# A change to a kernel

A Trainium2 kernel in raw Bass. Each change is traced through the code before it is run; then its result is given, and at the end why.

## The inputs

From the reference program:

~~~python
D_MODEL = 1024
BATCH = 1
SEQ = 512
DEPTH = 4
DEC_BATCH = 8
DEC_SEQ = 1
PAST_LEN = 2048
PAGE_SIZE = 128
N_MIXERS = 3
N_NSA = (DEPTH + 2) // 3
N_RWKV = (DEPTH + 1) // 3
N_CONV = DEPTH // 3
HEAD_DIM = 64
N_HEADS = D_MODEL // HEAD_DIM
N_KV_HEADS = 4
GROUP = N_HEADS // N_KV_HEADS
KV_W = N_KV_HEADS * HEAD_DIM
CMP_LEN = 32
CMP_STRIDE = 16
CMP_RATIO = CMP_LEN // CMP_STRIDE
CMP_HIDDEN = 2 * HEAD_DIM
SEL_BLOCK = 64
N_SEL = 16
WINDOW = 512
Q_BLOCK = 32
ROPE_THETA = 10000.0
NSA_IN = N_HEADS * HEAD_DIM + 6 * KV_W + 3 * N_HEADS
RWKV_HEAD = 64
RWKV_HEADS = D_MODEL // RWKV_HEAD
DECAY_LORA = 64
AAA_LORA = 64
GATE_LORA = 128
GN_EPS = RWKV_HEAD * 1e-5
CONV_W = 31
D_FF = -(-8 * D_MODEL // (3 * 256)) * 256
RMS_EPS = 1e-6
LN_EPS = 1e-5
kernel_name = 'hybrid_nsa_rwkv7_conformer_step'
~~~

The reference program's inputs, by name, type and shape:

~~~text
x_prompt: float32 [1, 512, 1024]
x_sample: float32 [8, 1, 1024]
cache_nsa: float32 [2, 160, 128, 4, 4, 64]
cache_nsa_win: float32 [2, 8, 512, 2, 4, 64]
state_rwkv_wkv: float32 [1, 8, 16, 64, 64]
state_rwkv_shift: float32 [1, 8, 1024]
state_conv: float32 [1, 8, 30, 1024]
page_table: int32 [8, 16]
norms: float32 [4, 2, 1024]
ffn_w_gu: float32 [4, 1024, 5632]
ffn_w_down: float32 [4, 2816, 1024]
nsa_w_in: float32 [2, 1024, 2608]
nsa_q_norm: float32 [2, 64]
nsa_k_norm: float32 [2, 3, 64]
nsa_cmp_pe: float32 [2, 2, 32, 64]
nsa_cmp_w1: float32 [2, 2, 32, 64, 128]
nsa_cmp_w2: float32 [2, 2, 128, 64]
nsa_w_out: float32 [2, 1024, 1024]
rwkv_mix: float32 [1, 6, 1024]
rwkv_w_rkv: float32 [1, 3, 1024, 1024]
rwkv_w0: float32 [1, 1024]
rwkv_w1: float32 [1, 1024, 64]
rwkv_w2: float32 [1, 64, 1024]
rwkv_a0: float32 [1, 1024]
rwkv_a1: float32 [1, 1024, 64]
rwkv_a2: float32 [1, 64, 1024]
rwkv_g1: float32 [1, 1024, 128]
rwkv_g2: float32 [1, 128, 1024]
rwkv_k_k: float32 [1, 1024]
rwkv_k_a: float32 [1, 1024]
rwkv_r_k: float32 [1, 16, 64]
rwkv_ln_w: float32 [1, 1024]
rwkv_ln_b: float32 [1, 1024]
rwkv_w_out: float32 [1, 1024, 1024]
conv_w_pw1: float32 [1, 1024, 2048]
conv_b_pw1: float32 [1, 2048]
conv_w_dw: float32 [1, 31, 1024]
conv_b_dw: float32 [1, 1024]
conv_ln_w: float32 [1, 1024]
conv_ln_b: float32 [1, 1024]
conv_w_pw2: float32 [1, 1024, 1024]
conv_b_pw2: float32 [1, 1024]
~~~

## The kernel

This version passes the check below. Parts that the changes do not touch are left out, as marked.

~~~python
from contextlib import ExitStack
import concourse.bass as bass
from concourse import mybir
import numpy as np
F32 = mybir.dt.float32
F32R = mybir.dt.float32r
I32 = mybir.dt.int32
ALU = mybir.AluOpType
ACT = mybir.ActivationFunctionType
AXX = mybir.AxisListType.X
P = 128
D = 1024
KC = D // P
SEQ = 512
NB = 8
T = SEQ + NB
HALF = T // 2
# ... lines 18 to 20 left out
HD = 64
NH = 16
NG = 4
KVW = NG * HD
PROJ = D + 6 * KVW + 3 * NH
PAST = 2048
PAGE = 128
NPAGE = PAST // PAGE
# ... lines 29 to 35 left out
        self.sem = sem
        self.base = 0
    def at(self, n):
        return self.base + n
    def close(self, n):
        self.base += n
class Core:
    def __init__(self, nc, ctx, io):
        self.nc, self.ctx, self.io = nc, ctx, io
        self.signals, self.kept, self.idle = {}, {}, []
        self.uid = 0
    def sig(self, name, pool_dma=False):
        found = self.kept if pool_dma else self.signals
        if name not in found:
            if self.idle and not pool_dma:
                found[name] = self.idle.pop()
            else:
                self.uid += 1
                found[name] = Signal(self.ctx.enter_context(self.nc.semaphore(f"{name}_{self.uid}")))
        return found[name]
# ... lines 56 to 61 left out
    def link(self, ins):
        self.n += 1
        ins.then_inc(self.done.sem, 1)
        self.eng.wait_ge(self.done.sem, self.done.at(self.n))
    def close(self):
        self.done.close(self.n)
def tiles(core, stage):
    nc = core.nc
    def sb(name, shape, dt=F32):
        core.uid += 1
        return stage.enter_context(nc.sbuf_tensor(f"{name}_{core.uid}", shape, dt))
    def ps(name, shape, dt=F32):
        core.uid += 1
        return stage.enter_context(nc.psum_tensor(f"{name}_{core.uid}", shape, dt))
    return sb, ps
# ... lines 77 to 79 left out
        mm = pe.matmul(ps[:, a, 0:HALF], core.ones[:, :], core.ssq[:, a * HALF:(a + 1) * HALF], start=True, stop=True)
# ... lines 81 to 129 left out
class SplitWeights:
    def __init__(self, core, sb, name, kn, width=P, raw=None, used=None, per=1):
# ... lines 132 to 141 left out
    def cut_hi(self, act, kn, n0, j=0, step=0, width=P):
# ... lines 143 to 147 left out
    def cut_lo(self, eng, kn, n0, j=0, step=0, width=P):
# ... lines 149 to 152 left out
    def products(self, pe, out, src_hi, src_lo, k0, kn, first, last, n0, j=0, step=0,
# ... lines 154 to 156 left out
        for a in range(2):
            cols = slice(a * HALF, (a + 1) * HALF)
# ... lines 159 to 166 left out
    def close(self, n):
        for u in range(2):
            self.raw_in[u].close(16 * ((n + 1 - u) // 2))
        for s in (self.hi_ready, self.lo_ready) + ((self.used,) if self.per == 1 else ()):
            s.close(n)
# ... lines 172 to 183 left out
        sb, ps = tiles(core, stage)
# ... lines 185 to 323 left out
def linear_pe(core, pe, slots, src, acc, n, first, K=KC):
# ... lines 325 to 346 left out
def split_linear_pe(core, pe, w, hi, lo, acc, n, n0=0):
# ... lines 348 to 352 left out
def split_linear_dve(core, dve, w, acc, n, n0=0, bias=None):
# ... lines 354 to 370 left out
def conv_stage(core, _):
    nc, io = core.nc, core.io
# ... lines 373 to 385 left out
    with ExitStack() as stage:
        sb, ps = tiles(core, stage)
        sq = sb("sq", [P, KC, T])
# ... lines 389 to 455 left out
        def _(act):
# ... lines 457 to 461 left out
            for c in range(KC):
                w.cut_hi(act, KC, 2 * c + 2)
                act.wait_ge(gsc_ready.sem, gsc_ready.at(c + 1))
                act.activation(gate[c % 2][:, :], gate[c % 2][:, :], ACT.Sigmoid,
                               bias=par[:, B_GATE, c:c + 1]).then_inc(sig_ready.sem, 1)
# ... lines 467 to 593 left out
MIX = ["k_k", "k_a", "r_k", "ln_w", "ln_b", "w0", "a0", "mix0", "mix1", "mix2", "mix3", "mix4", "mix5"]
def rwkv_project(core, stage, r, k, v, s, a, par):
    nc, io = core.nc, core.io
# ... lines 597 to 602 left out
    with ExitStack() as inner:
        sb, ps = tiles(core, inner)
# ... lines 605 to 611 left out
        up = [sb("up_w", [64, D]), sb("up_a", [64, D]), sb("up_g", [P, D])]
        low = [sb("low_w", [64, T]), sb("low_a", [64, T]), sb("low_g", [P, T])]
# ... lines 614 to 658 left out
        def _(act):
# ... lines 660 to 668 left out
            for n in range(3 * KC):
# ... lines 670 to 674 left out
                if m < 2:
                    bias = par[:, MIX.index(("w0", "a0")[m]), c:c + 1]
# ... lines 677 to 714 left out
def rwkv_prepare(core, stage, r, kk, k, v, s, a, wc, par):
    nc, io = core.nc, core.io
    names = ("kk_ready", "kksq_ready", "nsum_ready", "norm_ready", "inv_ready", "bc_ready", "kkn_ready", "cs_ready",
             "dcs_ready", "exp_ready", "exp_used", "rk_ready", "dot_ready", "bonus_ready")
    sg = {n: core.sig("rwkv_" + n) for n in names}
    const_in, stored = core.sig("rwkv_const_in"), core.sig("rwkv_bonus_stored")
    with ExitStack() as inner:
        sb, ps = tiles(core, inner)
# ... lines 723 to 727 left out
        sq = [sb(f"sq{u}", [P, T]) for u in range(2)]
# ... lines 729 to 855 left out
def rwkv_sample(core, stage, r, kk, k, v, s, a):
    nc, io = core.nc, core.io
    tr_ready, tok_ready = core.sig("rws_tr_ready"), core.sig("rws_tok_ready")
    spilled, vec_in, state_in = core.sig("rws_spilled"), core.sig("rws_vec_in"), core.sig("rws_state_in")
# ... lines 860 to 862 left out
    with ExitStack() as inner:
        sb, ps = tiles(core, inner)
        tok = sb("tok", [NB, 6, D])
        vec = sb("vec", [P, 6, HD])
        S = sb("S", [P, HD, HD])
# ... lines 868 to 874 left out
        R, W, K, V, KK, B = range(6)
# ... lines 876 to 944 left out
    nc, io = core.nc, core.io
# ... lines 946 to 949 left out
    sg = {n: core.sig("rwc_" + n) for n in names}
# ... lines 951 to 959 left out
        sb, ps = tiles(core, inner)
# ... lines 961 to 970 left out
        bank = ps("bank", [P, 8, 512])
        A_BANK, U_BANK, X_BANK, Y_BANK = 6, 0, 2, 3
        block = inner.enter_context(nc.Block())
        def at(name, n):
            return sg[name].sem, sg[name].at(n)
# ... lines 976 to 1188 left out
def rwkv_finish(core, stage, y, par):
    nc, io = core.nc, core.io
    names = ("mean_ready", "yc_ready", "sq_ready", "var_ready", "std_ready", "inv_ready", "bc_ready", "n_ready",
             "ln_ready", "bonus_done", "z_full", "z_hi", "z_ready")
    sg = {n: core.sig("rwf_" + n) for n in names}
    in_, bonus_in, lin_used = core.sig("rwf_in"), core.sig("rwf_bonus_in"), core.sig("lin_used")
    with ExitStack() as inner:
        sb, ps = tiles(core, inner)
# ... lines 1197 to 1200 left out
        sq = [sb(f"sq{u}", [P, T]) for u in range(2)]
# ... lines 1202 to 1305 left out
def rwkv_stage(core, _):
    with ExitStack() as stage:
        sb, _ps = tiles(core, stage)
# ... lines 1309 to 1321 left out
HG = NH // NG
CMP_LP = 16
SEG = 16
NSEG_P = SEQ // SEG
NC_P = NSEG_P - 1
NSEG_S = PAST // SEG
NC_S = NSEG_S - 1
NSLC = PAST // HD + 1
NSEL = 16
Q_COL, KV_COL, GATE_COL = 0, D, D + 6 * KVW
NWT = 4
NK = NPAGE + NWT
PGC = 2 * NG * 8 * 8
# ... lines 1335 to 1337 left out
    nc, io = core.nc, core.io
# ... lines 1339 to 1348 left out
        sb, ps = tiles(core, inner)
# ... lines 1350 to 1356 left out
        bank = ps("bank", [P, 8, 512])
# ... lines 1358 to 1467 left out
def nsa_heads(core, j, proj, qnT, qrT, kT, qblk, oT):
    nc, io = core.nc, core.io
    names = ("gain", "sq", "ss", "rt", "kd", "rope", "inv", "krope", "tr", "tr_done")
    sg = {n: core.sig("nsh_" + n) for n in names}
    in_, stored = core.sig("nsh_in"), core.sig("nsh_stored")
    NTT = NT + 1
    with ExitStack() as inner:
        sb, ps = tiles(core, inner)
        cos, sin = sb("cos", [P, NTT, HD]), sb("sin", [P, NTT, HD])
        gq, gk = sb("gq", [P, HD]), sb("gk", [P, 2, HD])
        sq = [core.hT[:].rearrange("p k t -> p (k t)")[:, 24 * HD * u:24 * HD * (u + 1)].rearrange("p (h d) -> p h d", d=HD)
              for u in range(2)]
        ss = [sb(f"ss{u}", [P, 24]) for u in range(2)]
# ... lines 1481 to 1485 left out
        bank = ps("bank", [P, 8, 512])
# ... lines 1487 to 1520 left out
        def _(pe):
# ... lines 1522 to 1540 left out
            for i in range(2):
                for c in range(8):
                    gp, n = c // HG, c % HG
# ... lines 1544 to 1554 left out
        def _(act):
            def squares(t):
                n = rows_of(t)
                if t >= 2:
                    act.wait_ge(sg["ss"].sem, sg["ss"].at(t - 1))
                act.activation(sq[t % 2][0:n, 0:NH], q_of(t), ACT.Square)
                act.activation(sq[t % 2][0:n, NH:24].rearrange("p (a g) d -> p a g d", a=2), k_of(t), ACT.Square
                               ).then_inc(sg["sq"].sem, 1)
            squares(0)
            for t in range(NTT):
# ... lines 1565 to 1567 left out
                act.wait_ge(sg["ss"].sem, sg["ss"].at(t + 1))
                act.activation(ss[t % 2][0:n, :], ss[t % 2][0:n, :], ACT.Sqrt, bias=core.col("eps_rms")[0:n],
                               scale=1.0 / HD).then_inc(sg["rt"].sem, 1)
# ... lines 1571 to 1582 left out
        half = HD // 2
        @block.gpsimd
        def _(pool):
            chain = Chain(core, pool, "pool_chain")
            for i in range(2):
                pool.memset(qblk[i][:], 0.0).then_inc(sg["gain"].sem, 1)
# ... lines 1589 to 1618 left out
        def _(dve):
# ... lines 1620 to 1623 left out
            def sums(t):
                n = rows_of(t)
                dve.wait_ge(sg["sq"].sem, sg["sq"].at(t + 1))
                dve.tensor_reduce(ss[t % 2][0:n, :], sq[t % 2][0:n], AXX, ALU.add).then_inc(sg["ss"].sem, 1)
            sums(0)
            for t in range(NTT):
# ... lines 1630 to 1636 left out
                dve.wait_ge(sg["rt"].sem, sg["rt"].at(t + 1))
# ... lines 1638 to 1658 left out
def nsa_compress_prompt(core, j, w1, w2, pe_emb, bias, g0, kcT, vc):
    nc, io = core.nc, core.io
    names = ("b", "b_done", "tr", "tr_done", "h", "h_done", "o", "v_done", "sq", "ss", "rt", "kn", "t", "t_done")
    sg = {n: core.sig("ncp_" + n) for n in names}
    in_ = core.sig("ncp_in")
    with ExitStack() as inner:
        sb, ps = tiles(core, inner)
# ... lines 1666 to 1668 left out
        hid = sb("hid", [P, 2, NG, NC_P])
        kn, sq = sb("kn", [NC_P, NG, HD]), sb("sq", [NC_P, NG, HD])
        kd = core.hT[:].rearrange("p k t -> p (k t)")[0:NC_P, 2048:2048 + 2 * KVW].rearrange(
            "p (g e d) -> p g e d", g=NG, e=2)
        ss = sb("ss", [NC_P, NG])
        bank = ps("bank", [P, 8, 512])
        block = inner.enter_context(nc.Block())
        def at(n, c):
            return sg[n].sem, sg[n].at(c)
# ... lines 1678 to 1683 left out
        def _(pe):
# ... lines 1685 to 1690 left out
            for n in range(64):
                s, g, lp = n // 32, n // 8 % NG, n % 8
# ... lines 1693 to 1698 left out
            for s in range(2):
                for i in range(CMP_LP):
                    r, lp = i // 8, i % 8
# ... lines 1702 to 1704 left out
            pe.wait_ge(*at("h_done", 2))
# ... lines 1706 to 1710 left out
            pe.wait_ge(*at("kn", 1))
# ... lines 1712 to 1717 left out
        def _(act):
            act.wait_ge(*at("b", 1))
            act.activation(bias[:, :], bank[:, 4, 0:2], ACT.Copy).then_inc(sg["b_done"].sem, 1)
            for i in range(4):
                act.wait_ge(*at("tr", i + 1))
                act.activation(segT[:, i // 2, 2 * (i % 2):2 * (i % 2) + 2].rearrange("p g l n -> p (g l n)"),
                               bank[:, i, :], ACT.Copy).then_inc(sg["tr_done"].sem, 1)
            act.wait_ge(*at("b_done", 1))
            for s in range(2):
                act.wait_ge(*at("h", s + 1))
                act.activation(hid[:, s].rearrange("p g n -> p (g n)"), bank[:, 5 + s, 0:NG * NC_P], ACT.Silu,
                               bias=bias[:, s:s + 1]).then_inc(sg["h_done"].sem, 1)
            act.wait_ge(*at("o", 1))
            act.activation(vc[:], bank[0:NC_P, 7, 256:512].rearrange("p (g d) -> p g d", d=HD), ACT.Copy
                           ).then_inc(sg["v_done"].sem, 1)
            act.activation(sq[:], bank[0:NC_P, 7, 0:256].rearrange("p (g d) -> p g d", d=HD), ACT.Square
                           ).then_inc(sg["sq"].sem, 1)
            act.wait_ge(*at("ss", 1))
            act.activation(ss[:], ss[:], ACT.Sqrt, bias=core.col("eps_rms")[0:NC_P], scale=1.0 / HD
                           ).then_inc(sg["rt"].sem, 1)
            act.wait_ge(*at("t", 1))
            act.activation(kcT[:].rearrange("p g n -> p (g n)"), bank[:, 0, 0:NG * NC_P], ACT.Copy
                           ).then_inc(sg["t_done"].sem, 1)
        @block.vector
        def _(dve):
            chain = Chain(core, dve, "dve_chain")
            dve.wait_ge(*at("sq", 1))
            dve.tensor_reduce(ss[:], sq[:], AXX, ALU.add).then_inc(sg["ss"].sem, 1)
            dve.wait_ge(*at("rt", 1))
# ... lines 1747 to 1752 left out
            ins.then_inc(sg["kn"].sem, 1)
# ... lines 1754 to 1762 left out
    nc, io = core.nc, core.io
    names = ("s", "smax", "exp")
    sg = {n: core.sig("nac_" + n) for n in names}
    in_ = core.sig("nac_in")
    with ExitStack() as inner:
        sb, ps = tiles(core, inner)
        madd, mone = sb("madd", [P, NT, NC_P]), sb("mone", [P, NT, NC_P])
        mx, den = [sb(f"mx{u}", [P, 2, HP]) for u in range(2)], [sb(f"den{u}", [P, 2, HP]) for u in range(2)]
        bank = ps("bank", [P, 8, 512])
        block = inner.enter_context(nc.Block())
        def at(n, c):
            return sg[n].sem, sg[n].at(c)
# ... lines 1775 to 1826 left out
        sg[n].close(NT)
    core.end_stage()
def nsa_attend_causal(core, proj, qrT, kT, pc, vc, oT):
# ... lines 1830 to 1836 stand in the diff
    jobs, first_job, last_job = [], [], []
    for u, (t, g, br) in enumerate(units):
        first_job.append(len(jobs))
# ... lines 1840 to 1855 left out
    with ExitStack() as inner:
        sb, ps = tiles(core, inner)
# ... lines 1858 to 1862 left out
        nm = sb("nm", [P, NS])
# ... lines 1864 to 1869 left out
        def at(n, c):
            return sg[n].sem, sg[n].at(c)
# ... lines 1872 to 1875 left out
            if b < 0:
                return bt[0:NC_P, n % 2, :], pcT[u // 2 % 2][0:NC_P, :]
            return bt[:, n % 2, :], prT[n % NPT][:, :]
# ... lines 1879 to 1884 stand in the diff
                t, g, br = units[i // 4]
                e, c = i % 2, 2 * g + i % 4 // 2
                if i >= NS:
                    pe.wait_ge(*at("exp", i - NS + 1))
                d = slice(64 * e, 64 * e + 64)
                pe.matmul(bs[:, i % NS, 0:P * (t + 1)], qrT[d, c, P * t:P * t + P], kT[d, br * NG + g, 0:P * (t + 1)],
                          start=True, stop=True).then_inc(sg["s"].sem, 1)
            def turn(n):
# ... lines 1893 to 1898 left out
                for hh in range(HG):
                    cols = slice(P * (hh % 2 * 2 + hh // 2), P * (hh % 2 * 2 + hh // 2) + P)
# ... lines 1901 to 1930 left out
        def _(act):
            for i, n in order():
                if n is None:
# ... lines 1934 to 1940 left out
                    act.activation(pr[u % NPR][:, hh, 0:P * (t + 1)], bs[:, i % NS, 0:P * (t + 1)], ACT.Exp,
                                   bias=nm[:, i % NS:i % NS + 1], accum_out=den[u % 2][:, hh:hh + 1]
                                   ).then_inc(sg["exp"].sem, 1)
                elif n % 2:
# ... lines 1945 to 1953 left out
                    act.activation(dst, src, ACT.Copy).then_inc(sg["pa"].sem, 1)
        @block.gpsimd
        def _(pool):
# ... lines 1957 to 1960 left out
            for u in range(NU):
# ... lines 1962 to 1964 left out
                pool.tensor_tensor(x, x, coef[u % 2][:, :].rearrange("p (h o) -> p h o", o=1)
                                   .broadcast_to([P, HG, P * (t + 1)]), ALU.mult).then_inc(sg["scaled"].sem, 1)
# ... lines 1967 to 2014 left out
            chain.close()
    in_.close(16)
    total = {"s": 4 * NU, "mask": 4 * NU, "max": 4 * NU, "exp": 4 * NU, "coef": NU, "scaled": NU, "tr": NJ,
# ... lines 2018 to 2023 stand in the diff
        self.pt = sb("pt", [1, NB * NPAGE], I32)
        self.c2s, self.grp = sb("c2s", [NC_S, NSLC]), sb("grp", [P, P])
        self.keep, self.force = sb("keep", [P, NSLC]), sb("force", [P, NSLC])
        self.own = sb("own", [P, NB])
        self.q, self.gate = sb("q", [P, HD]), sb("gate", [P, 3])
def page_loader(pt, src, dst, landed, b, first, end, step=4):
    def load(eng):
        with eng.Fori(first // step, end // step) as p:
            for i in range(step):
                page = eng.value_load(pt[0:1, bass.ds(p * step + i + NPAGE * b, 1)], min_val=0, max_val=src.shape[0] - 1)
# ... lines 2034 to 2042 stand in the diff
    pg_in = [core.sig(f"nss_pg_in{u}") for u in range(2)]
# ... lines 2044 to 2050 stand in the diff
        kcT = sb("kcT", [P, 2, NC_S])
        bh = [ps(f"bh{u}", [P, 512]) for u in range(2)]
        bs, bo, btc = ps("bs", [P, NPAGE // 4, 512]), ps("bo", [P, 512]), ps("btc", [P, 512])
        bt, bc = btc[:, 0:2 * NC_S], btc[:, 2 * NC_S:2 * NC_S + NH]
# ... lines 2055 to 2060 stand in the diff
        def _(sync):
            sync.dma_start(pt[:], io["page_table"]).then_inc(pt_in.sem, 16)
            sync.wait_ge(pt_in.sem, pt_in.at(16))
            for b in range(NB):
                if b >= 2:
# ... lines 2066 to 2072 stand in the diff
            new = io["s_new"].rearrange("(s g) b d -> s (g b) d", g=NG)
            for i in range(4):
                for n in range(HG):
                    pool.dma_start((new_k, new_v)[i % 2][n::HG, i // 2, :], new[i]).then_inc(new_in.sem, 16)
            pool.dma_start(local.q[:], io["s_q"].rearrange("g b (n d) -> (g b n) d", d=HD)).then_inc(new_in.sem, 16)
            pool.dma_start(local.gate[:], io["s_g3"].rearrange("g b (n j) -> (g b n) j", j=3)).then_inc(new_in.sem, 16)
# ... lines 2079 to 2081 left out
            pool.wait_ge(new_in.sem, new_in.at(16 * (4 * HG + 7)))
        @block.tensor
        def _(pe):
            def compress(b):
                pe.wait_ge(*at("h_done", 4 * b + 4))
                if b:
                    pe.wait_ge(*at("v_done", b))
                    pe.wait_ge(*at("kn", b))
# ... lines 2090 to 2094 left out
            def turn(b):
                pe.wait_ge(*at("kn", b + 1))
                if b:
                    pe.wait_ge(*at("t_done", b))
                for gp in range(2):
                    mm = pe.transpose(bt[:, gp * NC_S:(gp + 1) * NC_S], kn[:, 2 * gp:2 * gp + 2, :],
                                      core.ident[0:NC_S, 0:NC_S])
                mm.then_inc(sg["t"].sem, 1)
            def score(b):
                pe.wait_ge(*at("t_done", b + 1))
                if b:
                    pe.wait_ge(*at("c_done", b))
# ... lines 2107 to 2112 stand in the diff
                for q in range(4):
                    s, gp = q // 2, q % 2
# ... lines 2115 to 2130 stand in the diff
                    for g in range(NG):
                        mm = pe.matmul(bs[32 * g:32 * g + 32, q, :].rearrange("p (k n) -> p k n", k=4), qz[:, g, b, :],
                                       pages[u][:, 4 * q:4 * q + 4, PGC + g // 2 * P:PGC + (g // 2 + 1) * P],
                                       start=(b == 0), stop=(b == NB - 1))
                mm.then_inc(sg["sc"].sem, 1)
            for step in (compress, turn, score):
                step(NB - 1)
        @block.scalar
        def _(act):
            def compress(b):
                act.wait_ge(*at("o", b + 1))
                if b:
                    act.wait_ge(*at("ss", b))
                act.activation(sq[:], bo[0:NC_S, 0:256].rearrange("p (g d) -> p g d", d=HD), ACT.Square
                               ).then_inc(sg["sq"].sem, 1)
                act.activation(vcs[:, b, :], bo[0:NC_S, 256:512], ACT.Copy).then_inc(sg["v_done"].sem, 1)
                act.wait_ge(*at("ss", b + 1))
                act.activation(ss[:], ss[:], ACT.Sqrt, bias=core.col("eps_rms")[0:NC_S], scale=1.0 / HD
                               ).then_inc(sg["rt"].sem, 1)
            def turn(b):
                act.wait_ge(*at("t", b + 1))
                act.activation(kcT[:], bt[:, 0:2 * NC_S].rearrange("p (g c) -> p g c", g=2), ACT.Copy
                               ).then_inc(sg["t_done"].sem, 1)
            def score(b):
                act.wait_ge(*at("c", b + 1))
                act.activation(Sc[:, :].rearrange("p (g b n) -> p g b n", g=NG, b=NB)[:, :, b, :],
# ... lines 2157 to 2162 stand in the diff
                    n = 4 * b + q
# ... lines 2164 to 2174 stand in the diff
                step(NB - 1)
        @block.vector
        def _(dve):
            chain = Chain(core, dve, "dve_chain")
            dve.memset(qz[:], 0.0).then_inc(sg["qz"].sem, 1)
            dve.wait_ge(*at("qz", 1))
            for g in range(NG):
                d = slice(64 * (g % 2), 64 * (g % 2) + 64)
# ... lines 2183 to 2189 stand in the diff
                chain.link(dve.reciprocal(ss[:], ss[:]))
                if b:
                    dve.wait_ge(*at("t", b))
                chain.link(dve.tensor_tensor(kn[:], bo[0:NC_S, 0:256].rearrange("p (g d) -> p g d", d=HD),
                                             ss[:].rearrange("p (g o) -> p g o", o=1).broadcast_to([NC_S, NG, HD]),
# ... lines 2195 to 2207 stand in the diff
    names = ("scT", "nmx", "ecmp", "p", "pT", "pT_done", "blk", "blk_done", "grp", "win", "nm", "masked", "exp", "e",
# ... lines 2209 to 2221 stand in the diff
        wV.append(wkf[:, NK * P + NPAGE * KVW:NK * P + NK * KVW].rearrange("p (k n) -> p k n", n=KVW))
        pc, pT = sb("pc", [P, NC_S]), sb("pT", [NC_S, 2, P])
        small = sb("small", [P, 20])
        den = sb("den", [P, 5])
# ... lines 2226 to 2232 stand in the diff
        fin, fin2 = sb("fin", [P, HD]), sb("fin2", [P, 2, HD])
        probT = wkf[:, 0:NK * P].rearrange("p (k n) -> p k n", n=P)
        bank = ps("bank", [P, 8, 512])
        block = inner.enter_context(nc.Block())
        NMX, DEN_C, R_C, SN, M, EN, DEN, RD, NM, WN = (slice(0, 1), slice(1, 2), slice(2, 3), slice(3, 5), slice(5, 7),
                                                       slice(7, 9), slice(9, 11), slice(11, 13), slice(13, 15), slice(15, 17))
# ... lines 2239 to 2241 left out
        def at(n, c=1):
            return sg[n].sem, sg[n].at(c)
        def y_of(b, window):
            return (2 * (b // 2) + window) * HD
        def load_values(eng, b, first, end):
# ... lines 2247 to 2264 stand in the diff
            act.activation(pc[:, :], bank[:, 0, 0:NC_S], ACT.Exp, bias=small[:, NMX], accum_out=small[:, DEN_C]
                           ).then_inc(sg["ecmp"].sem, 1)
            for i in range(2):
                act.wait_ge(*at("pT", i + 1))
                act.activation(pT[:, i, :], bank[0:NC_S, 1, i * P:(i + 1) * P], ACT.Copy).then_inc(sg["pT_done"].sem, 1)
                if i == 0:
                    act.wait_ge(*at("blk"))
                    act.activation(blk[:, :], bank[:, 2, 0:NSLC], ACT.Copy).then_inc(sg["blk_done"].sem, 1)
            act.wait_ge(*at("nm"))
            for i in range(4):
                act.wait_ge(*at("masked", i + 1))
                act.activation(past[:, QP * i:QP * (i + 1)], past[:, QP * i:QP * (i + 1)], ACT.Exp, bias=small[:, 13:14],
                               accum_out=den[:, i:i + 1]).then_inc(sg["exp"].sem, 1)
            act.activation(win, win, ACT.Exp, bias=small[:, 14:15], accum_out=den[:, 4:5]).then_inc(sg["exp"].sem, 1)
            act.activation(small[:, EN], small[:, EN], ACT.Exp).then_inc(sg["e"].sem, 1)
            for i in range(0, NK // 4, 2):
# ... lines 2281 to 2287 stand in the diff
            act.wait_ge(*at("turned"))
            act.activation(o[:, :], bank[:, 3, 0:P], ACT.Copy).then_inc(sg["o_done"].sem, 1)
        @block.tensor
        def _(pe):
            pe.transpose(bank[:, 0, 0:NC_S], Sc[:, :], core.ident[0:NC_S, 0:NC_S]).then_inc(sg["scT"].sem, 1)
            pe.wait_ge(*at("p"))
            pe.transpose(bank[0:NC_S, 1, 0:P], pc[:, :], core.ident[:, :]).then_inc(sg["pT"].sem, 1)
            pe.wait_ge(*at("pT_done"))
            pe.matmul(bank[:, 2, 0:NSLC], pT[:, 0, :], local.c2s[:, :], start=True, stop=True).then_inc(sg["blk"].sem, 1)
            pe.wait_ge(*at("blk_done"))
            pe.matmul(bank[:, 2, 64:64 + NSLC], local.grp[:, :], blk[:, :], start=True, stop=True).then_inc(sg["grp"].sem, 1)
            pe.wait_ge(*at("p", 2))
            pe.transpose(bank[0:NC_S, 1, P:2 * P], pc[:, :], core.ident[:, :]).then_inc(sg["pT"].sem, 1)
# ... lines 2301 to 2322 left out
            for b in range(NB):
# ... lines 2324 to 2326 left out
                pe.wait_ge(v_in[u].sem, v_in[u].at(16 * (NPAGE + 1) * (b // NVS + 1)))
# ... lines 2328 to 2339 left out
        def _(dve):
# ... lines 2341 to 2346 left out
            dve.tensor_reduce(small[:, NMX], bank[:, 0, 0:NC_S], AXX, ALU.max, negate=True).then_inc(sg["nmx"].sem, 1)
# ... lines 2348 to 2374 left out
            dve.tensor_tensor(small[:, EN], small[:, SN], small[:, M], ALU.subtract).then_inc(sg["nm"].sem, 1)
            for i in range(4):
                part, n = blocks[:, 8 * i:8 * i + 8, :], [P, 8, HD]
# ... lines 2378 to 2409 left out
                ins = dve.scalar_tensor_tensor(out=fin2[:, e, :], in0=y[1], scalar=rd[:, 1, NB - 1:NB], in1=fin[:, :],
                                               op0=ALU.mult, op1=ALU.add)
            ins.then_inc(sg["out"].sem, 1)
# ... lines 2413 to 2418 stand in the diff
        sg[n].close({"p": 2, "pT": 2, "pT_done": 2, "masked": 4, "exp": 5, "wT": 5, "wT_act": 3, "wT_dve": 2, "pv": NB,
                     "taken": NB - 1}.get(n, 1))
    core.end_stage()
def nsa_out(core, j, oT, o):
    nc, io = core.nc, core.io
    hi_done, lo_done = core.sig("nso_hi"), core.sig("nso_lo")
    lin_used = core.sig("lin_used")
    with ExitStack() as inner:
        sb, ps = tiles(core, inner)
        o_hi, o_lo = sb("o_hi", [P, KC, T], F32R), sb("o_lo", [P, KC, T], F32R)
        w = SplitWeights(core, sb, "nso_w", KC)
        sq = [sb(f"sq{u}", [P, T]) for u in range(2)]
# ... lines 2431 to 2443 left out
        def _(act):
            for c in range(KC):
                act.activation(o_hi[:, c, 0:SEQ], oT[:, c, :], ACT.Copy).then_inc(hi_done.sem, 1)
# ... lines 2447 to 2475 left out
        s.close(KC + 2)
    core.end_stage()
def nsa_stage(core, layer):
# ... lines 2479 to 2484 stand in the diff
        bias, g0 = sb("cmp_bias", [P, 2]), sb("cmp_gain", [P, HD])
        qblk = [sb(f"qblk{i}", [P, 2, NB, 8]) for i in range(2)]
        with ExitStack() as prompt:
            sbp, _ps = tiles(core, prompt)
# ... lines 2489 to 2495 left out
            with ExitStack() as early:
                sbe, _ps = tiles(core, early)
                qnT, kcT = sbe("qnT", [P, HP, SEQ]), sbe("kcT", [P, NG, NC_P])
                nsa_heads(core, j, proj, qnT, qrT, kT, qblk, oT)
                nsa_compress_prompt(core, j, w1, w2, pe_emb, bias, g0, kcT, vc)
                nsa_attend_compressed(core, proj, qnT, kcT, pc)
            nsa_attend_causal(core, proj, qrT, kT, pc, vc, oT)
        Sc, vcs = sb("Sc", [NC_S, P]), sb("vcs", [NC_S, NB, KVW])
        prob = sb("prob", [P, NK * P])
# ... lines 2505 to 2514 stand in the diff
def begin_stage(core):
    nc, io = core.nc, core.io
# ... lines 2517 to 2522 stand in the diff
    core.gains = sb("gains", [P, 2 * DEPTH, KC])
    core.ones = sb("ones", [P, P])
    core.ident = sb("ident", [P, P])
    core.cols = sb("cols", [P, len(CONST_COLS)])
    core.col = lambda name: core.cols[:, CONST_COLS.index(name):CONST_COLS.index(name) + 1]
    loaded, squared, added = (core.sig("begin_" + n) for n in ("loaded", "squared", "added"))
    x_in = [core.sig(f"begin_x_in{i}") for i in range(4)]
    with ExitStack() as stage:
        block = stage.enter_context(nc.Block())
        @block.sync
        def _(sync):
            for i in range(4):
                sync.dma_start(core.xT[:, 2 * i:2 * i + 2], io["xT"][:, 2 * i:2 * i + 2]).then_inc(x_in[i].sem, 16)
# ... lines 2536 to 2538 left out
            sync.dma_start(core.cols[:], io["c_cols"]).then_inc(loaded.sem, 16)
            sync.wait_ge(loaded.sem, loaded.at(64))
        @block.scalar
        def _(act):
            for k in range(KC):
                if k % 2 == 0:
                    act.wait_ge(x_in[k // 2].sem, x_in[k // 2].at(16))
                act.activation(core.hT[:, k, :], core.xT[:, k, :], ACT.Square).then_inc(squared.sem, 1)
        @block.vector
        def _(dve):
            for k in range(1, KC):
# ... lines 2550 to 2552 left out
                dve.tensor_tensor(core.ssq[:, :], core.ssq[:, :], core.hT[:, k, :], ALU.add).then_inc(added.sem, 1)
# ... lines 2554 to 2559 left out
def end_stage(core):
    nc, io = core.nc, core.io
    stored = core.sig("end_stored")
    with ExitStack() as stage:
        block = stage.enter_context(nc.Block())
        @block.sync
        def _(sync):
            sync.dma_start(io["yT"], core.xT[:]).then_inc(stored.sem, 16)
# ... lines 2568 to 2572 left out
        core = Core(nc, ctx, io)
# ... lines 2574 to 2579 left out
def chunked(w, k, n):
    K, N = w.shape[-2:]
# ... lines 2582 to 2621 left out
    for m, (down, up) in enumerate(((rwkv_w1, rwkv_w2), (rwkv_a1, rwkv_a2), (rwkv_g1, rwkv_g2))):
# ... lines 2623 to 2632 left out
    a["c_level"] = np.stack([(s >> l + 1 == t >> l + 1) & ((t >> l) % 2 == 1) & ((s >> l) % 2 == 0)
                             for l in range(LEVELS)], 1).astype(np.float32)
def nsa_layouts(a, cache_nsa, cache_nsa_win, page_table, nsa_w_in, nsa_q_norm, nsa_k_norm, nsa_cmp_pe, nsa_cmp_w1,
# ... lines 2636 to 2643 stand in the diff
    w = cache_nsa_win.reshape(n, NB, NWT, P, 2, KVW)
    a["cache_win"] = cache_nsa_win.reshape(n, NB, NWT * P, 2 * KVW)
    a["cache_wkT"] = w[:, :, :, :, 0].reshape(n, NB, NWT, P, 2, P).transpose(0, 1, 5, 4, 2, 3)
    a["cache_wv"] = w[:, :, :, :, 1].transpose(0, 1, 3, 2, 4)
    a["nsa_w_in"] = nsa_w_in.reshape(n, KC, P, PROJ).transpose(0, 2, 1, 3)
# ... lines 2649 to 2656 left out
    half = HD // 2
# ... lines 2658 to 2676 left out
    a["c_own"] = (i[:, None] // HG % NB == np.arange(NB)[None, :]).astype(f)
OUTPUTS = {"yT": (P, KC, T), "conv_prompt": (P, KC, HIST), "conv_sample": (P, KC, NB, HIST), "shift_out": (P, KC, NB + 1),
           "wkv_prompt": (P, HP, HD), "wkv_sample": (NB * NH, HD, HD),
# ... lines 2680 to 2686 stand in the diff
    y, shift = tokens(o["yT"]), tokens(o["shift_out"])
    wkv = o["wkv_prompt"].reshape(2, HD, HP, HD).transpose(2, 0, 3, 1).reshape(1, 1, NH, HD, HD)
    return tuple(np.ascontiguousarray(v) for v in (
        y[None, 0:SEQ], y[SEQ:T, None],
        o["rows_prompt"].reshape(2, 1, SEQ, 4, NG, HD), o["rows_sample"].reshape(2, NB, 1, 4, NG, HD),
        o["win_prompt"].reshape(2, 1, SEQ, 2, NG, HD), o["win_sample"].reshape(2, NB, SEQ, 2, NG, HD),
# ... lines 2693 to 2701 left out
    io = {}
    for name, a in arrays.items():
        io[name] = nc.dram_tensor(f"in_{name}", a.shape, _mybir.dt.from_np(a.dtype), kind="ExternalInput").ap()
    for name, shape in OUTPUTS.items():
        io[name] = nc.dram_tensor(f"out_{name}", shape, F32, kind="ExternalOutput").ap()
    for name, shape in SCRATCH.items():
        io[name] = nc.dram_tensor(name, shape, F32, kind="Internal").ap()
# ... lines 2709 to 2711 left out
~~~

## The check

Each version is built for the chip and then run in the instruction-level simulator with its race detector on. The run must end, and the outputs must be finite and agree with the reference within bounds. A version can fail by a data race, a semaphore race, a deadlock, NaN or inf, wrong values, a read of memory that it has not written, or a refusal by the build. The simulator fills memory that was never written with NaN and refuses most reads of bytes that still belong to an earlier tile.

## Change 1, to the kernel above

~~~diff
--- before.py
+++ after.py
@@ -1830,7 +1830,7 @@
     nc, io = core.nc, core.io
     names = ("s", "mask", "max", "exp", "coef", "scaled", "tr", "pd", "pa", "pv", "o_done", "zero")
     sg = {n: core.sig("nat_" + n) for n in names}
-    in_ = core.sig("nat_in")
+    in_, spilled = core.sig("nat_in"), core.sig("nat_spilled")
     units = [(t, g, br) for t in range(NT) for g in range(NG) for br in range(2)]
     NU = len(units)
     NS, NPR, NPT, LAG = 4, 3, 4, 2
@@ -1879,6 +1879,8 @@
         @block.sync
         def _(sync):
             sync.dma_start(diag[:], io["c_causal"]).then_inc(in_.sem, 16)
+            sync.dma_start(io["s_x"], core.xT[:]).then_inc(spilled.sem, 16)
+            sync.wait_ge(spilled.sem, spilled.at(16))
         @block.tensor
         def _(pe):
             def scores(i):
@@ -2018,6 +2020,7 @@
              "pd": (NJ + 1) // 2, "pa": NJ // 2, "pv": NJ, "o_done": NU // 2, "zero": 4}
     for n, c in total.items():
         sg[n].close(c)
+    spilled.close(16)
     core.end_stage()
 class SampleConsts:
     def __init__(self, core, sb):
@@ -2034,9 +2037,11 @@
                 eng.dma_start(dst[:, bass.ds(p * step + i, 1), :], src[bass.ds(page, 1)].rearrange("o p n -> p o n")
                               ).then_inc(landed.sem, 16)
     return load
-def nsa_sample_scores(core, j, w1, w2, bias, g0, qblk, qz, Sc, vcs, prob, new_k, new_v, local, V0, wV0):
+def nsa_sample_scores(core, j, w1, w1_lo, w2, bias, g0, qblk, qz, Sc, vcs, prob, new_k, new_v, local, pages0, pages0_lo,
+                      V0, wV0):
     nc, io = core.nc, core.io
-    names = ("h", "h_done", "sc", "sc_done", "o", "v_done", "sq", "ss", "rt", "kn", "t", "t_done", "c", "c_done", "qz")
+    names = ("h", "h_done", "sc", "sc_done", "o", "v_done", "sq", "ss", "rt", "kn", "t", "t_done", "c", "c_done", "qz", "up", "low",
+             "w_up", "w_low", "even")
     sg = {n: core.sig("nss_" + n) for n in names}
     pt_in, new_in = core.sig("nss_pt_in"), core.sig("nss_new_in", pool_dma=True)
     v0_in = core.sig("nsv_v_in0", pool_dma=True)
@@ -2044,7 +2049,12 @@
     with ExitStack() as inner:
         sb, ps = tiles(core, inner)
         pt = local.pt
-        pages = [sb(f"pages{u}", [P, NPAGE, PGC + 2 * P]) for u in range(2)]
+        with ExitStack() as once:
+            pages1_lo = tiles(core, once)[0]("pages1_lo", [P, NPAGE, PGC + 2 * P], F32R)
+        pages, pages_lo = [pages0, sb("pages1", [P, NPAGE, PGC + 2 * P])], [pages0_lo, pages1_lo]
+        w1_hi = core.h_upper[:, 0:2 * CMP_LP * P].rearrange("p (s i n) -> p s i n", s=2, i=CMP_LP)
+        even = [sb(f"even{u}", [P, 2, NSEG_S // 2 - 1]) for u in range(2)]
+        ring = [core.x_upper[:, 2048 * u:2048 * (u + 1)].rearrange("p (k n) -> p k n", k=NPAGE) for u in range(2)]
         hid = [sb(f"hid{u}", [P, 2, NG, NC_S]) for u in range(2)]
         kn, sq = sb("kn", [NC_S, NG, HD]), sb("sq", [NC_S, NG, HD])
         ss = sb("ss", [NC_S, NG])
@@ -2055,6 +2065,8 @@
         block = inner.enter_context(nc.Block())
         def at(n, c):
             return sg[n].sem, sg[n].at(c)
+        def part(n, half):
+            return slice(NPAGE // 2 * half, NPAGE // 2 * (half + 1)), slice(128 * (n % 4), 128 * (n % 4) + 128)
         def load_pages(eng, b, first, end):
             page_loader(pt, io["cache_kT"][j], pages[b % 2], pg_in[b % 2], b, first, end)(eng)
         @block.sync
@@ -2066,7 +2078,8 @@
                     sync.wait_ge(*at("h", 4 * (b - 1)))
                     sync.wait_ge(*at("sc", b - 1))
                 load_pages(sync, b, 0, NPAGE // 2 if b == 0 else NPAGE)
-            sync.dma_start(wV0[:], io["cache_wv"][j, 0]).then_inc(v0_in.sem, 16)
+            sync.wait_ge(*at("sc", NB - 1))
+            sync.dma_start(wV0, io["cache_wv"][j, 0]).then_inc(v0_in.sem, 16)
             page_loader(pt, io["cache_v"][j], V0, v0_in, 0, 0, NPAGE)(sync)
         @block.gpsimd
         def _(pool):
@@ -2107,6 +2120,7 @@
                 for gp in range(2):
                     mm = pe.matmul(bc[0:NC_S, gp * 8:gp * 8 + 8], kcT[:, gp, :], qblk[0][:, gp, b, :], start=True, stop=True)
                 mm.then_inc(sg["c"].sem, 1)
+            pe.wait_ge(*at("w_low", 1))
             for b in range(NB):
                 u = b % 2
                 pe.wait_ge(pg_in[u].sem, pg_in[u].at(16 * NPAGE * (b // 2 + 1)))
@@ -2115,16 +2129,19 @@
                     n = 4 * b + q
                     if n >= 2:
                         pe.wait_ge(*at("h_done", n - 1))
-                    o = bh[n % 2][:, 0:2 * (NSEG_S + 1)].rearrange("p (g c) -> p g c", g=2)
-                    x = pages[u][:, :, 0:PGC].rearrange("p pg (s g l n) -> p s g l pg n", s=2, g=NG, l=8)
+                    x_lo = pages_lo[u][:, :, 128 * q:128 * q + 128].rearrange("p pg (l x n) -> p l x pg n", l=8, x=4)
+                    x_hi = ring[n % 2].rearrange("p pg (l x n) -> p l x pg n", l=8, x=4)
+                    pe.wait_ge(*at("low", 2 * n + 2))
                     for i in range(CMP_LP):
                         r, lp = i // 8, i % 8
-                        mm = pe.matmul(o[:, :, 1 - r:1 - r + NSEG_S].rearrange("p g (pg n) -> p g pg n", n=8),
-                                       w1[:, s, i, :], x[:, s, 2 * gp:2 * gp + 2, lp], start=(i == 0),
-                                       stop=(i == CMP_LP - 1), skip_group_check=True)
+                        for m, (w, x) in enumerate(((w1_lo, x_hi), (w1_hi, x_lo), (w1_hi, x_hi))):
+                            mm = pe.matmul(bh[n % 2][:, 128 * (1 - r):128 * (1 - r) + 256]
+                                           .rearrange("p (x pg n) -> p x pg n", x=4, pg=NPAGE),
+                                           w[:, s, i, :], x[:, lp], start=(i == 0 and m == 0),
+                                           stop=(i == CMP_LP - 1 and m == 2), skip_group_check=True)
                     mm.then_inc(sg["h"].sem, 1)
-                    if b and q < 3:
-                        (compress, turn, score)[q](b - 1)
+                    if b and q != 1:
+                        (compress, None, turn, score)[q](b - 1)
                 if b == 0:
                     pe.wait_ge(*at("qz", 2))
                 for q in range(NPAGE // 4):
@@ -2157,6 +2174,18 @@
                                bc[0:NC_S, 0:NH].rearrange("p (g n) -> p g n", g=NG), ACT.Copy).then_inc(sg["c_done"].sem, 1)
             act.wait_ge(pt_in.sem, pt_in.at(16))
             load_pages(act, 0, NPAGE // 2, NPAGE)
+            act.activation(w1_hi, w1[:], ACT.Copy).then_inc(sg["w_up"].sem, 1)
+            def upper(n):
+                b, u = n // 4, n // 4 % 2
+                if n % 4 == 0:
+                    act.wait_ge(pg_in[u].sem, pg_in[u].at(16 * NPAGE * (b // 2 + 1)))
+                if n >= 2:
+                    act.wait_ge(*at("h", n - 1))
+                for half in range(2):
+                    pg, cols = part(n, half)
+                    act.activation(ring[n % 2][:, pg, :], pages[u][:, pg, cols], ACT.Copy).then_inc(sg["up"].sem, 1)
+            for n in range(2):
+                upper(n)
             for b in range(NB):
                 for q in range(4):
                     s, gp = q // 2, q % 2
@@ -2164,11 +2193,16 @@
                     act.wait_ge(*at("h", n + 1))
                     if q == 0 and b >= 2:
                         act.wait_ge(*at("o", b - 1))
-                    act.activation(hid[b % 2][:, s, 2 * gp:2 * gp + 2, :],
-                                   bh[n % 2][:, 0:2 * (NSEG_S + 1)].rearrange("p (g c) -> p g c", g=2)[:, :, 1:NSEG_S],
-                                   ACT.Silu, bias=bias[:, s:s + 1]).then_inc(sg["h_done"].sem, 1)
-                    if b and q < 3:
-                        (compress, turn, score)[q](b - 1)
+                    out = hid[b % 2][:, s, 2 * gp:2 * gp + 2, :]
+                    if n + 2 < 4 * NB:
+                        upper(n + 2)
+                    act.wait_ge(*at("even", n + 1))
+                    act.activation(out[:, :, 0:NC_S:2], bh[n % 2][:, 128:256].rearrange("p (g m) -> p g m", g=2), ACT.Silu,
+                                   bias=bias[:, s:s + 1])
+                    act.activation(out[:, :, 1:NC_S:2], even[n % 2][:], ACT.Silu, bias=bias[:, s:s + 1]
+                                   ).then_inc(sg["h_done"].sem, 1)
+                    if b and q != 1:
+                        (compress, None, turn, score)[q](b - 1)
             act.wait_ge(*at("sc", NB))
             act.activation(prob[:, 0:PAST], bs[:].rearrange("p q n -> p (q n)"), ACT.Copy).then_inc(sg["sc_done"].sem, 1)
             for step in (compress, turn, score):
@@ -2183,7 +2217,16 @@
                 ins = dve.tensor_copy(qz[d, g].rearrange("p b (c n) -> p (b c) n", n=HG)[:, 0:NB * NB:NB + 1, :],
                                       qblk[1][d, g // 2, :, HG * (g % 2):HG * (g % 2) + HG])
             ins.then_inc(sg["qz"].sem, 1)
-            for b in range(NB):
+            dve.wait_ge(*at("w_up", 1))
+            dve.tensor_tensor(w1_lo[:], w1[:], w1_hi.bitcast(F32), ALU.subtract).then_inc(sg["w_low"].sem, 1)
+            def lower(n):
+                u = n // 4 % 2
+                for half in range(2):
+                    pg, cols = part(n, half)
+                    dve.wait_ge(*at("up", 2 * n + half + 1))
+                    dve.tensor_tensor(pages_lo[u][:, pg, cols], pages[u][:, pg, cols], ring[n % 2][:, pg, :].bitcast(F32),
+                                      ALU.subtract).then_inc(sg["low"].sem, 1)
+            def norm(b):
                 dve.wait_ge(*at("sq", b + 1))
                 dve.tensor_reduce(ss[:], sq[:], AXX, ALU.add).then_inc(sg["ss"].sem, 1)
                 dve.wait_ge(*at("rt", b + 1))
@@ -2195,13 +2238,28 @@
                                              ALU.mult))
                 dve.tensor_tensor(kn[:], kn[:], g0[0:NC_S, :].rearrange("p (o d) -> p o d", o=1)
                                   .broadcast_to([NC_S, NG, HD]), ALU.mult).then_inc(sg["kn"].sem, 1)
+            def evens(n):
+                a, c = (bh[n % 2][:, 256 * i:256 * i + 128].rearrange("p (g m) -> p g m", g=2) for i in range(2))
+                dve.wait_ge(*at("h", n + 1))
+                chain.link(dve.tensor_copy(even[n % 2][:], c[:, :, 0:NSEG_S // 2 - 1]))
+                dve.tensor_tensor(even[n % 2][:], even[n % 2][:], a[:, :, 1:NSEG_S // 2], ALU.add).then_inc(sg["even"].sem, 1)
+            for n in range(4 * NB + 2):
+                if n >= 2:
+                    if n >= 4:
+                        dve.wait_ge(*at("h_done", n - 3))
+                    evens(n - 2)
+                if n < 4 * NB:
+                    lower(n)
+                if n % 4 == 2 and 4 < n < 4 * NB:
+                    norm(n // 4 - 1)
+            norm(NB - 1)
             chain.close()
     pt_in.close(16)
     new_in.close(16 * (4 * HG + 7))
     for u in range(2):
         pg_in[u].close(16 * NPAGE * NB // 2)
     for n in names:
-        sg[n].close({"h": 4 * NB, "h_done": 4 * NB, "sc_done": 1, "qz": 2}.get(n, NB))
+        sg[n].close({"h": 4 * NB, "h_done": 4 * NB, "sc_done": 1, "qz": 2, "up": 8 * NB, "low": 8 * NB, "even": 4 * NB, "w_up": 1, "w_low": 1}.get(n, NB))
     core.end_stage()
 def nsa_sample_attend(core, j, qz, Sc, vcs, prob, kn, vn, local, V, wV, o):
     nc, io = core.nc, core.io
@@ -2209,13 +2267,13 @@
              "wT", "wT_act", "wT_dve", "cmp", "pv", "taken", "out", "turned", "o_done")
     sg = {n: core.sig("nsv_" + n) for n in names}
     wk_in, before_in = core.sig("nsv_wk_in", pool_dma=True), core.sig("nsv_before_in", pool_dma=True)
-    NVS = len(V) + 3
+    NVS = len(V) + 1
+    x_back = core.sig("nsv_x_back", pool_dma=True)
     v_in = [core.sig(f"nsv_v_in{u}", pool_dma=True) for u in range(NVS)]
     pt, q, gate = local.pt, local.q, local.gate
     with ExitStack() as inner:
         sb, ps = tiles(core, inner)
-        V = V + [sb(f"V{u}", [P, NPAGE, KVW]) for u in range(len(V), NVS - 1)]
-        wV = wV + [sb(f"wV{u}", [P, NWT, KVW]) for u in range(len(wV), NVS - 1)]
+        V, wV = list(V), list(wV)
         wk = sb("wk", [P, NB, 2, NWT * P])
         wkf = wk[:].rearrange("p b g n -> p (b g n)")
         V.append(wkf[:, NK * P:NK * P + NPAGE * KVW].rearrange("p (k n) -> p k n", n=KVW))
@@ -2226,7 +2284,8 @@
         rd = sb("rd", [P, 2, NB])
         blk, score, top = sb("blk", [P, NSLC]), sb("score", [P, NSLC]), sb("top", [P, NSLC - 1])
         before = sb("before", [P, NSLC, NSLC])
-        gt, eq = sb("gt", [P, NSLC, NSLC]), sb("eq", [P, NSLC, NSLC])
+        gt, eq = (core.xT[:].rearrange("p k t -> p (k t)")[:, NSLC * NSLC * i:NSLC * NSLC * (i + 1)]
+                  .rearrange("p (a b) -> p a b", a=NSLC) for i in range(2))
         madd = sb("madd", [P, NSLC])
         prod = sb("prod", [P, 2, HD])
         mine_c = sb("mine_c", [P, NB, HD])
@@ -2247,18 +2306,24 @@
             page_loader(pt, io["cache_v"][j], V[b % NVS], v_in[b % NVS], b, first, end)(eng)
         @block.sync
         def _(sync):
-            for b in range(1, NB):
+            for b in (*range(1, NVS - 2), *range(NVS - 1, NB)):
                 if b == NVS - 1:
                     sync.wait_ge(*at("win"))
                 if b >= NVS:
                     sync.wait_ge(*at("pv", b - NVS + 1))
-                sync.dma_start(wV[b % NVS][:], io["cache_wv"][j, b]).then_inc(v_in[b % NVS].sem, 16)
-                load_values(sync, b, 0, NPAGE if b < 3 else NPAGE // 2)
+                sync.dma_start(wV[b % NVS], io["cache_wv"][j, b]).then_inc(v_in[b % NVS].sem, 16)
+                load_values(sync, b, 0, NPAGE if b < NVS - 1 else NPAGE // 2)
         @block.gpsimd
         def _(pool):
             pool.dma_start(before[:], io["c_before"]).then_inc(before_in.sem, 16)
             for b in range(NB):
                 pool.dma_start(wk[:, b], io["cache_wkT"][j, b].rearrange("p g t n -> p g (t n)")).then_inc(wk_in.sem, 16)
+            b = NVS - 2
+            pool.dma_start(wV[b], io["cache_wv"][j, b]).then_inc(v_in[b].sem, 16)
+            load_values(pool, b, 0, NPAGE)
+            pool.wait_ge(*at("nm"))
+            pool.dma_start(core.xT[:], io["s_x"]).then_inc(x_back.sem, 16)
+            pool.wait_ge(x_back.sem, x_back.at(16))
         @block.scalar
         def _(act):
             act.wait_ge(*at("nmx"))
@@ -2281,7 +2346,7 @@
                 act.wait_ge(*at("wT", i + 1))
                 act.activation(probT[:, 4 * i:4 * i + 4, :].rearrange("p k n -> p (k n)"), bank[:, 3 + i, :], ACT.Copy
                                ).then_inc(sg["wT_act"].sem, 1)
-            for b in range(3, NB):
+            for b in range(NVS - 1, NB):
                 if b >= NVS:
                     act.wait_ge(*at("pv", b - NVS + 1))
                 load_values(act, b, NPAGE // 2, NPAGE)
@@ -2413,6 +2478,7 @@
             chain.close()
     wk_in.close(16 * NB)
     before_in.close(16)
+    x_back.close(16)
     for u in range(NVS):
         v_in[u].close(16 * (NPAGE + 1) * len(range(u, NB, NVS)))
     for n in names:
@@ -2479,6 +2545,10 @@
     j = layer // 3
     with ExitStack() as stage:
         sb, _ps = tiles(core, stage)
+        with ExitStack() as once:
+            sbo, _ps = tiles(core, once)
+            sbo("before_w1", [P, KC * SEQ + P])
+            w1_lo = sbo("cmp_w1_lo", [P, 2, CMP_LP, P], F32R)
         oT, o = sb("oT", [P, KC, SEQ]), sb("o", [P, P])
         w1, w2 = sb("cmp_w1", [P, 2, CMP_LP, P]), sb("cmp_w2", [P, 2, HD])
         pe_emb = sb("pe_emb", [P, 2, CMP_LP])
@@ -2505,10 +2575,16 @@
         qz = sb("qz", [P, NG, NB, 32])
         kn, vn = sb("new_k", [P, 2, HD]), sb("new_v", [P, 2, HD])
         local = SampleConsts(core, sb)
-        V = [core.hT[:].rearrange("p k t -> p (k t)")[:, 0:NPAGE * KVW].rearrange("p (k n) -> p k n", k=NPAGE),
-             w1[:].rearrange("p s i n -> p (s i n)").rearrange("p (k n) -> p k n", k=NPAGE)]
-        wV = [sb("wV0", [P, NWT, KVW])]
-        nsa_sample_scores(core, j, w1, w2, bias, g0, qblk, qz, Sc, vcs, prob, kn, vn, local, V[0], wV[0])
+        with ExitStack() as once:
+            pages_lo = tiles(core, once)[0]("pages_lo", [P, NPAGE, PGC + 2 * P], F32R)
+        pages = sb("pages", [P, NPAGE, PGC + 2 * P])
+        room = pages[:].rearrange("p k n -> p (k n)")
+        VN, WN = NPAGE * KVW, NWT * KVW
+        V = [room[:, 0:VN], room[:, VN:2 * VN], core.hT[:].rearrange("p k t -> p (k t)")[:, 0:VN],
+             w1[:].rearrange("p s i n -> p (s i n)")]
+        V = [x.rearrange("p (k n) -> p k n", k=NPAGE) for x in V]
+        wV = [room[:, 2 * VN + WN * u:2 * VN + WN * (u + 1)].rearrange("p (k n) -> p k n", k=NWT) for u in range(4)]
+        nsa_sample_scores(core, j, w1, w1_lo, w2, bias, g0, qblk, qz, Sc, vcs, prob, kn, vn, local, pages, pages_lo, V[0], wV[0])
         nsa_sample_attend(core, j, qz, Sc, vcs, prob, kn, vn, local, V, wV, o)
         nsa_out(core, j, oT, o)
 CONST_COLS = ["eps_rms", "eps_ln", "eps_gn", "neg_half_exp", "one", "tiny"]
@@ -2517,6 +2593,8 @@
     ctx = core.ctx
     def sb(name, shape, dt=F32):
         return ctx.enter_context(nc.sbuf_tensor(name, shape, dt))
+    with ExitStack() as once:
+        core.x_upper, core.h_upper = (once.enter_context(nc.sbuf_tensor(n, [P, KC * T], F32R)) for n in ("x_upper", "h_upper"))
     core.xT = sb("xT", [P, KC, T])
     core.hT = sb("hT", [P, KC, T])
     core.ssq = core.hT[:, 0, :]
@@ -2636,8 +2714,8 @@
                 nsa_cmp_w2, nsa_w_out, **rest):
     n, pool = cache_nsa.shape[:2]
     a["page_table"] = page_table.reshape(1, NB * NPAGE)
-    c = cache_nsa[:, :, :, 0:2].reshape(n, pool, 8, 8, 2, 2, NG, HD)
-    cmp_ = c.transpose(0, 1, 4, 7, 5, 6, 3, 2).reshape(n, pool, P, PGC)
+    c = cache_nsa[:, :, :, 0:2].reshape(n, pool, 4, 2, 8, 2, 2, 2, 2, HD)
+    cmp_ = c.transpose(0, 1, 5, 9, 6, 7, 4, 3, 8, 2).reshape(n, pool, P, PGC)
     ks = cache_nsa[:, :, :, 2].reshape(n, pool, P, 2, 2, HD).transpose(0, 1, 4, 5, 3, 2).reshape(n, pool, P, 2 * P)
     a["cache_kT"] = np.concatenate([cmp_, ks], 3)
     a["cache_v"] = cache_nsa[:, :, :, 3].reshape(n, pool, P, KVW)
@@ -2680,7 +2758,7 @@
            "rows_prompt": (2, SEQ, 4 * KVW), "rows_sample": (2, NB, 4 * KVW), "win_prompt": (2, SEQ, 2 * KVW),
            "win_sample": (2, NB, SEQ, 2 * KVW)}
 SCRATCH = {"s_gate": (P, KC, T), "s_bonus": (P, KC, T), "s_vec": (NB, 6, D), "s_y": (NB, D),
-           "s_new": (4 * NG, NB, HD), "s_q": (NG, NB, HG * HD), "s_g3": (NG, NB, HG * 3)}
+           "s_x": (P, KC, T), "s_new": (4 * NG, NB, HD), "s_q": (NG, NB, HG * HD), "s_g3": (NG, NB, HG * 3)}
 def results(o):
     def tokens(v):
         return v.transpose(2, 1, 0).reshape(v.shape[2], D)
~~~

### Trace

1. The hunks in order.
 - `nsa_attend_causal`: stores `core.xT` to `s_x`, semaphore `spilled`.
 - `nsa_sample_scores`: new arguments and names; F32R aliases `w1_lo`, `pages_lo`, `w1_hi` (hT bytes), `ring` (xT bytes); `even`.
 - V0/wV0 load now waits on `sc`.
 - PE: three products per `i`, output layout changed. ACT: `upper`. DVE: `lower`, `norm`, `evens`; closes extended.
 - `nsa_sample_attend`: NVS is `len(V) + 1`, `gt`/`eq` sit in xT, slot 3 loads on gpsimd, xT is restored.
 - `nsa_stage`, `begin_stage`: allocation for the aliases; V/wV inside `pages`.
 - Host layout of `cmp_`, scratch `s_x`.

2. Do the aliases land on the bytes meant? `before_w1` has 8*512+128 = 4224 floats; `oT` 4096 plus `o` 128 is the same, so `w1_lo` (4096) covers `w1`. `pages_lo` and `pages1_lo` are freed just before an equal-sized tile is taken. `x_upper`/`h_upper` are 4160 floats each, as are xT/hT. Every F32R read follows an F32R write: ACT writes `w1_hi` and `ring`, DVE writes `w1_lo` and `pages_lo`. Both matmul operands are F32R in all three products.

3. Host layout. A page's tokens are (m 4, parity 2, l 8, two 2). The transpose gives partition (two, d), then s, gp, l, parity, g', m. Each q = 2s+gp owns 8*4*4 = 128 columns, matching `128 * q`. `x[:, lp]` is [P,4,16,4] = 256 columns in the order even g0, even g1, odd g0, odd g1, 64 each.

4. Output arithmetic. r=0 writes 128:384, r=1 writes 0:256. Columns 128:256 hold r0 of segment 2m plus r1 of segment 2m+1: block 2m. Block 2m+1 needs r0 of odd m (256:384) plus r1 of even m+1 (0:128). `evens` adds `c[:, :, 0:63]` and `a[:, :, 1:64]`. Outputs `0:127:2` number 64 and `1:127:2` number 63. The values agree.

5. Does the late first write to 0:128 accumulate onto old data? The start matmul clears the whole 2 KiB bank's bits (Trainium skill, PSUM page), and no other start enters that bank before the group ends. At i=8 columns 0:128 have clear bits and overwrite, while 128:256 add. This is the intended sum.

6. Do ACT and DVE collide on bank `bh[n % 2]`? DVE waits `h` n+1, links its copy, adds, then increments `even`. ACT waits `even` n+1 before its first read. PE refills the bank only after `h_done` n-1. Reads are serial, so no bank conflict.

7. Reuse of `even[n%2]`: evens(2) runs at loop n=4 after `h_done` 1, block 0's read; evens(31) at n=33 waits 30, block 29's read. Closed by those waits.

8. Ring and pages. upper(n) waits `h` n-1, the matmul of n-2, itself behind `low` 2(n-2)+2, so DVE's ring read is over as well. lower(n) half 0 waits `up` 2n+1 and half 1 waits 2n+2: the in-place subtraction follows ACT's read of the same bytes. PE waits `low` 2n+2. A page reload for b waits `h` 4(b-1) and `sc` b-1; those imply all ACT and DVE accesses to b-2.

9. Deadlock, first trips. ACT does w1_hi, upper(0), upper(1). DVE does w1_lo, lower(0), lower(1). PE runs n=0, giving h=1. ACT does upper(2) before waiting on `even`; DVE does evens(0), then lower(2). At DVE n=6: `h_done` 3, evens(4), lower(6), norm(0). lower(6) needs upper(6), done by ACT at n=4 before compress(0). norm(0) needs `sq` 1 from that compress, which needs PE's compress(0) after n=4. ACT's wait on `ss` 1 is then met.

10. Middle and end. PE n=6 needs low 14 (lower(6)), then turn(0) needs `kn` 1, right behind it on DVE. ACT n=6 calls upper(8), which needs page set 2; sync needs h 4 and sc 1, both past. At the end DVE runs to n=33, evens(31), then norm(7). ACT's last compress waits `ss` 8, which norm(7) gives. Counts: up 64, low 64, even 32, matching 8*NB, 8*NB, 4*NB. No cycle.

11. Could the shared bank `btc` collide now that turn moved to q=2? PE turn(b) at n=4(b+1)+2 has waited `h_done` 4(b+1)+1, which ACT issues after score(b-1) in order. The `bc` read is over.

12. V0 is `room[:, 0:4096]`, wV0 `room[:, 8192:9216]`, both in pages0. sync waits `sc` 7, after set 6, the last in pages0. Sets 1 and 2 go to pages and hT, set 3 to w1, all in the next stage. room uses 8192+4096 = 12288 = 16*768 floats exactly.

13. Value slots, NVS = 5: sync loads 1, 2, 4..7; gpsimd loads 3; ACT loads the upper halves of 4..7. Slot 3 is filled once, by one queue. b=5 waits `pv` 1, slot 0's consumer. Each slot receives 17 DMAs, as the close says.

14. xT: stored and waited on in the causal stage, before the ring writes it. `gt`/`eq` take 2*1089 = 2178 of 4160 floats. The restore waits `nm`. Their readers stand in lines left out; the printed order puts `nm` ahead of the masking, and nothing printed reads them later. `x_back` is waited before the stage ends, so `nsa_out` sees xT whole.

15. Space. Scores: minus wV0 4096, plus `even` 1008 bytes. Attend: plus 49152-4096, minus 45056 for V/wV and 8712 for gt/eq, so smaller. `nsa_out` gains 45056; its visible tiles with about 24 KiB of weights make about 62 KB above a stage of about 145 KB, near 207,000 of about 212,800 bytes. It fits by this rough sum, though hidden tiles keep the total open.

16. Forecast: no fault is established. The riskiest new access is `evens` reading `bh[n % 2]` beside ACT, closed by `act.wait_ge(*at("even", n + 1))`. Remaining doubt lies in the hidden `gt`/`eq` reads and the `nsa_out` space. The run should finish with correct values.

Verdict before the run: it passes the check (chance of passing: 83 in 100).

### Result

The version passed the check. It also gave the right result on a Trainium2 chip.

## Why change 1 passed

A near version failed with a data race:

~~~text
PsumBankConflict: PSUM bank conflict (core 0): Activation READ(bh0_126) and the earlier DVE READ(bh0_126) both use PSUM bank 0, partitions 0-31, and nothing orders them: the earlier instruction is DVE instruction #539 and engine Activation is only synchronized with DVE instructions through #536.
Prior Instruction I-8206 : DVE TensorCopy wait:S[begin_added_3]>=111 out=[dt.float32@even0_118_set:[[126, 128], [1, 126]]] in=[dt.float32@bh0_126_set+256:[[512, 128], [64, 2], [1, 63]]]  update:S[dve_chain_131]++1
[cut]
~~~

From that version to this one:

~~~diff
--- before.py
+++ after.py
@@ -2195,9 +2195,9 @@
                         act.wait_ge(*at("o", b - 1))
                     out = hid[b % 2][:, s, 2 * gp:2 * gp + 2, :]
-                    act.activation(out[:, :, 0:NC_S:2], bh[n % 2][:, 128:256].rearrange("p (g m) -> p g m", g=2), ACT.Silu,
-                                   bias=bias[:, s:s + 1])
                     if n + 2 < 4 * NB:
                         upper(n + 2)
                     act.wait_ge(*at("even", n + 1))
+                    act.activation(out[:, :, 0:NC_S:2], bh[n % 2][:, 128:256].rearrange("p (g m) -> p g m", g=2), ACT.Silu,
+                                   bias=bias[:, s:s + 1])
                     act.activation(out[:, :, 1:NC_S:2], even[n % 2][:], ACT.Silu, bias=bias[:, s:s + 1]
                                    ).then_inc(sg["h_done"].sem, 1)
~~~

The easiest place to break is the bank `bh[n % 2]`, which now has two readers after each product group. DVE's `evens` takes columns 256:384 and 0:128, and ACT's first Silu takes 128:256. Both engines are released by the same increment, `h` n+1.

The rule is from the skill's PSUM page: two engines on one bank and quadrant collide, reads against reads and disjoint columns included. The checker's message applies the same rule.

In this version `act.wait_ge(*at("even", n + 1))` stands before ACT's first read of the bank. `even` is incremented by DVE's add, which is issued after the linked copy has finished, so both DVE reads are over. PE refills the bank only after `h_done` n-1, which ACT's second Silu increments. One engine at a time uses the bank.

The near version issued the 128:256 Silu before `upper(n + 2)` and before the `even` wait. Its message names an Activation READ of `bh0_126` against DVE instruction #539, the TensorCopy into `even0_118` from `bh0_126_set+256`. ACT was synchronized with DVE only through #536. The ACT instruction is cut from the message, but the moved Silu is the only ACT instruction in this stage that reads `bh`, so it is the other party. The lines that differ only put that Silu behind the wait.

The trace in hindsight. The forecast was right. Step 6 decided it: it placed ACT's first read of `bh[n % 2]` behind `even` n+1 and DVE's two reads before that count.

Step 13 is false in "Each slot receives 17 DMAs, as the close says". With eight batches and five slots, slots 0, 1 and 2 are filled twice and receive 34 each. Only slots 3 and 4 receive 17. The close scales by `len(range(u, NB, NVS))`.

Step 14 rested on left-out readers of `gt` and `eq`. Step 15 took the weights in `nsa_out` as about 24 KiB, a guess. The pass settles that the build finds room and that the checker sees no race on `xT` in this run.

To carry over. When a change makes a second engine read a PSUM bank that another engine also reads, check that one reader waits for the other's last read. Disjoint columns and a shared wait on the producing matmul do not keep them apart.
